# A change to a kernel

A Trainium2 kernel in raw Bass. Each change is traced through the code before it is run; then its result is given, and at the end why.

## The inputs

From the reference program:

~~~python
D_MODEL = 1024
BATCH = 1
SEQ = 128
DEPTH = 2
DEC_BATCH = 1
DEC_SEQ = 128
PAST_LEN = 128
GRID_W = 64
HEAD_DIM = 64
N_MOD = 6
RMS_EPS = 1e-6
N_ATTN_LAYERS = (DEPTH + 1) // 2
N_REC_LAYERS = DEPTH // 2
A_HEADS = D_MODEL // (2 * HEAD_DIM)
A_KV_HEADS = A_HEADS // 4
WINDOW = 128
ROPE_BASE = 10000.0
QBLK = 128
B_HEADS = D_MODEL // (2 * HEAD_DIM)
NA_ROWS = 8
NA_COLS = 16
C_DIM = D_MODEL // 2
C_SHORT = 3
C_EMB = 33
C_FFN = 64
HYENA_MIN_DECAY = math.log(1e-2) / 1.5
HYENA_MAX_DECAY = math.log(1e-2) / 0.3
D_KDIM = 128
D_VDIM = 128
D_HEADS = (D_MODEL // 2) // D_VDIM
D_CHUNK = 32
N_EXPERTS = 64
TOP_K = 8
D_EXPERT = 256
D_SHARED = 256
ROUTE_SCALE = 2.5
MOE_BLK = 128
A_Q = A_HEADS * HEAD_DIM
A_KV = A_KV_HEADS * HEAD_DIM
B_W = B_HEADS * HEAD_DIM
ATTN_SPLITS = (A_Q, A_KV, A_KV, B_W, B_W, B_W)
ATTN_IN = A_Q + 2 * A_KV + 3 * B_W
D_KTOT = D_HEADS * D_KDIM
D_VTOT = D_HEADS * D_VDIM
REC_SPLITS = (3 * C_DIM, D_KTOT, D_KTOT, D_KTOT, D_VTOT, D_VTOT)
~~~

The reference program's inputs, by name, type and shape:

~~~text
x_prompt: float32 [1, 128, 1024]
x_sample: float32 [1, 128, 1024]
cache_a_k: float32 [1, 1, 128, 2, 64]
cache_a_v: float32 [1, 1, 128, 2, 64]
cache_b_k: float32 [1, 1, 128, 8, 64]
cache_b_v: float32 [1, 1, 128, 8, 64]
state_d_fwd: float32 [1, 1, 4, 128, 128]
state_d_bwd: float32 [1, 1, 4, 128, 128]
c: float32 [1, 1024]
c_ctx: float32 [1024]
w_ada: float32 [2, 1024, 6144]
b_ada: float32 [2, 6144]
norm_mix: float32 [2, 1024]
norm_ffn: float32 [2, 1024]
w_in_attn: float32 [1, 1024, 2304]
w_out_attn: float32 [1, 1024, 1024]
sink_a: float32 [1, 8]
rpb_b: float32 [1, 8, 15, 31]
w_in_rec: float32 [1, 1024, 4096]
w_out_rec: float32 [1, 1024, 1024]
conv_w: float32 [1, 3, 1536]
conv_b: float32 [1, 1536]
filt_w1: float32 [1, 33, 64]
filt_b1: float32 [1, 64]
filt_w2: float32 [1, 64, 64]
filt_b2: float32 [1, 64]
filt_w3: float32 [1, 64, 64]
filt_b3: float32 [1, 64]
filt_freq: float32 [1, 64]
filt_w4: float32 [1, 64, 1024]
d_skip: float32 [1, 512]
lb_fwd: float32 [2, 512]
lb_bwd: float32 [2, 512]
norm_d: float32 [1, 128]
w_router: float32 [2, 1024, 64]
router_bias: float32 [2, 64]
w_gate: float32 [2, 64, 1024, 256]
w_up: float32 [2, 64, 1024, 256]
w_down: float32 [2, 64, 256, 1024]
ws_gate: float32 [2, 1024, 256]
ws_up: float32 [2, 1024, 256]
ws_down: float32 [2, 256, 1024]
final_norm: float32 [1024]
~~~

## The kernel

This version passes the check below. Parts that the changes do not touch are left out, as marked.

~~~python
from contextlib import ExitStack
import math
import numpy as np
import concourse.bass as bass
from concourse import mybir
F32 = mybir.dt.float32
BF16 = mybir.dt.bfloat16
I32 = mybir.dt.int32
U8 = mybir.dt.uint8
U32 = mybir.dt.uint32
ALU = mybir.AluOpType
ACT = mybir.ActivationFunctionType
AX = mybir.AxisListType.X
P = 128
D = 1024
KC = D // P
G = 2
NT = 4
# ... lines 19 to 21 left out
EPS = 1e-6
NE, FE = 64, 256
HD = 64
# ... lines 25 to 27 left out
GRID_W, NA_COLS = 64, 16
NHD = 4
# ... lines 30 to 34 left out
BIG = 1e30
# ... lines 36 to 41 left out
def constants():
    t = np.arange(P)
    out = {}
# ... lines 45 to 50 stand in the diff
        if back:
            u, x = P - 1 - u, P - 1 - x
        blocks = []
        for m in LEVELS:
            mid = (x // (2 * m)) * 2 * m + m
            blocks.append(np.where((x // m) % 2 == 1, (u >= mid) & (u <= x), (u > x) & (u < mid)))
        blocks.append(u <= x)
        return np.concatenate(blocks, axis=1)
# ... lines 59 to 80 left out
    pos = np.stack([t // GRID_W, t % GRID_W], axis=1)
# ... lines 82 to 84 left out
    cs = np.clip(col - NA_COLS // 2, 0, GRID_W - NA_COLS)
# ... lines 86 to 97 left out
    return (place, np.concatenate(list(out.values()), axis=1).astype(np.float32),
            np.concatenate(masks, axis=1).astype(np.float32))
def trunk_kernel(nc, A, out, place):
    stages = []
# ... lines 102 to 107 left out
    UNITS = [(0, True, hk, 0, 4) for hk in range(2)] + [(0, False, r, 0, 4) for r in range(2)]
    UNITS += [(1, True, hk, b, 2) for hk in range(2) for b in (0, 2)]
    UNITS += [(1, False, r, b, 2) for r in range(2) for b in (0, 2)]
    NU = len(UNITS)
# ... lines 112 to 124 left out
    for l in range(2):
        if l == 1:
            stages += [("hTmix1", 4)] + [(("gate", i, 1), 1) for i in range(8)]
            stages += [("proj1", 16), ("hyena", 6)]
            for g in range(G):
                stages += [(f"glaT{g}", 3)] + [(("E", g, n), 1) for n in range(8)]
                for lev in range(8):
                    stages += [(("S", g, lev), 1)]
                    stages += [(("E", g, 8 + 2 * lev + n), 1) for n in range(2)] if lev < 4 else []
# ... lines 134 to 145 stand in the diff
            return ctx.enter_context(nc.sbuf_tensor(name, shape, dt))
        def sem(name):
            return ctx.enter_context(nc.semaphore(name))
        ncst = max(b for _, b in place.values())
        cst = sb("cst", [P, ncst])
        lmask = sb("lmask", [P, 8 * P], U8)
        x = sb("x", [P, G, D])
        xn = sb("xn", [P, G, D])
        hT = sb("hT", [P, KC, G * P])
# ... lines 155 to 158 left out
        wk = big[:, 20480:32768]
        cvec = sb("cvec", [P, G, KC])
        csg = sb("csg", [P, G, KC])
        cT = sb("cT", [P, KC, ROWS])
        mod = sb("mod", [P, 2, 4, KC, G])
        gain = sb("gain", [P, 4, KC])
        wr = sb("wr", [P, KC, NE])
# ... lines 166 to 169 left out
        gx = sb("gx", [P, G, NU_E])
        rkg = sb("rkg", [P, G, NU_E, 4], BF16)
        cnt = sb("cnt", [P, NE])
        top = sb("top", [P, 8])
        onehot = sb("onehot", [P, 2, G, 2, CAP], BF16)
        back = sb("back", [P, G * P], BF16)
        sl = sb("sl", [P, 2])
        eint = sb("eint", [P, NX], I32)
# ... lines 178 to 184 stand in the diff
        banks = [ctx.enter_context(nc.psum_tensor(f"bank{i}", [P, 512], F32)) for i in range(8)]
        def cs(name, a=0, n=None):
            lo, hi = place[name]
            return cst[:, lo + a:(lo + a + n if n is not None else hi)]
        ident = cs("ident")
# ... lines 190 to 197 left out
        pbuf = wk[:, 5760:6784].rearrange("p (a n) -> p a n", a=2)
        pTbuf = wk[:, 6784:7808].rearrange("p (a n) -> p a n", a=2)
# ... lines 200 to 205 stand in the diff
        shf = wk[:, 6144:8192].rearrange("p (b a n) -> p b a n", b=2, a=2)
        hyt = wk[:, 8192:10240].rearrange("p (g a n) -> p g a n", g=G, a=2)
        hyp = wk[:, 6144:6656]
        spec = sb("spec", [P, 3, 512])
# ... lines 210 to 218 left out
        E = wk[:, 0:8192].rearrange("p (r h l t) -> p r h l t", r=2, h=NHD, l=8)
# ... lines 220 to 223 left out
        QK = hT[:, :, :].rearrange("p (b a h) t -> p b a (h t)", b=2, a=2)
# ... lines 225 to 227 left out
        hg = wk[:, 7168:7168 + 2 * KC * P].rearrange("p (b c t) -> p b c t", b=2, c=KC)
# ... lines 229 to 233 left out
        pick = wk[:, 11712:12096].rearrange("p (r k e) -> p r k e", r=NX, k=3)
        pe1 = wk[:, 12096:12224].rearrange("p (r e) -> p r e", r=NX)
# ... lines 236 to 241 stand in the diff
        fng = wk[:, 2048:3072]
        mm_done = sem("mm_done")
        ev_done = sem("ev_done")
        cst0_in, cst_in = sem("cst0_in"), sem("cst_in")
        x_in = sem("x_in")
# ... lines 247 to 261 left out
        dve_step, act_step, pool_step = sem("dve_step"), sem("act_step"), sem("pool_step")
        c_sig, c_ready = sem("c_sig"), sem("c_ready")
# ... lines 264 to 269 stand in the diff
        sh_gu, sh_sg, sh_h, sh_y = (sem(f"sh_{k}") for k in ("gu", "sg", "h", "y"))
        oh_ready, rk_ready = sem("oh_ready"), sem("rk_ready")
# ... lines 272 to 278 left out
        OV = [{k: sem(f"over{l}_{k}") for k in ("in", "gu", "sg", "step", "h", "y", "add")} for l in range(2)]
# ... lines 280 to 296 left out
        T = {k: n for n, k in enumerate(sequence)}
        order = [w_cols[name, l][i] for name, l, i in sequence]
        tile_job = []
        for name, l, i in sequence:
            if name == "ada":
                tile_job += [J["ada", i, l]]
# ... lines 303 to 309 stand in the diff
            eng.wait_ge(wt_in[n % 3], 16 * (n // 3 + 1))
        MB = [[banks[(J[f"pos{l}"] + 1 + i) % 8] for i in range(8)] for l in range(2)]
# ... lines 312 to 318 left out
        def fill(pe, j):
            if j >= 8:
                pe.wait_ge(ev_done, j - 7)
            return banks[j % 8]
        def take(eng, j):
            eng.wait_ge(mm_done, j + 1)
            if j:
                eng.wait_ge(ev_done, j)
            return banks[j % 8]
        def drained(eng, j):
            eng.wait_ge(ev_done, j + 1)
        def decayed(eng, lev, which, parts):
# ... lines 331 to 333 left out
            dst = QK[:, lev % 2, which, :].rearrange("p (h t) -> p h t", h=NHD)
            for src, r, k in parts:
                ins = eng.tensor_tensor(par(dst, k), par(glaT[:, src], k), par(E[:, r, :, lev - 1, :], k), ALU.mult)
# ... lines 337 to 339 left out
        def _(sp):
            sp.dma_start(cvec[:, 0, :], A["c_ctx"].rearrange("(p c) -> p c", c=KC)).then_inc(cvec_in, 16)
            sp.dma_start(cvec[:, 1, :], A["c"].rearrange("a (p c) -> (a p) c", c=KC)).then_inc(cvec_in, 16)
            def load_tiles(a, b, early=()):
                for n in range(a, b):
                    if n >= 3 and n - 3 not in early:
                        sp.wait_ge(mm_done, tile_job[n - 3] + 1)
                    sp.dma_start(slot(n), order[n]).then_inc(wt_in[n % 3], 16)
                    if n == 0:
                        sp.dma_start(cst[:, 0:early_cst], A["cst"][:, 0:early_cst]).then_inc(cst0_in, 16)
                    if n == 1:
                        sp.dma_start(x[:, 0, :], A["x_prompt"][0]).then_inc(x_in, 16)
                        sp.dma_start(x[:, 1, :], A["x_sample"][0]).then_inc(x_in, 16)
                    if n == 3:
                        sp.dma_start(cst[:, early_cst:], A["cst"][:, early_cst:]).then_inc(cst_in, 16)
            def load_gate_up(k, wg, wu, s):
                for i, w in enumerate((wg, wu)):
                    sp.dma_start(gu_slot[k][:, i], w.rearrange("(p c) f -> p c f", c=KC)).then_inc(s, 16)
            def load_down(k, wd, s):
                sp.dma_start(d_slot[k], wd.rearrange("(p c) n -> p c n", c=2)).then_inc(s, 16)
            def of(w, l, e):
                return A[w][l, bass.ds(e, 1)].rearrange("a k n -> (a k) n") if not isinstance(e, int) else A[w][l, e]
# ... lines 362 to 368 stand in the diff
                for e in (1, 2, 3, 0):
                    if e == 0:
                        sp.wait_ge(sh_gu, l + 1)
                    load_gate_up(e, of("w_gate", l, e), of("w_up", l, e), gu_in[l][e])
                    if e == 0:
                        sp.wait_ge(sh_y, l + 1)
                    load_down(e, of("w_down", l, e), d_in[l][e])
                def load_pair(p, j, ids):
                    sp.wait_ge(gu_done, l * NP + p - 1)
                    for q in range(2):
                        load_gate_up(2 * j + q, of("w_gate", l, ids[q]), of("w_up", l, ids[q]), gu_in[l][2 * j + q])
                    sp.wait_ge(y_filled, 2 * (l * NP + p - 1))
# ... lines 381 to 385 left out
                sp.wait_ge(res_ready, l + 1)
                load_pair(NP - 1, 0, [sp.value_load(eint[0:1, r:r + 1], min_val=0, max_val=NE - 1) for r in range(NX)])
                sp.wait_ge(flag_ready, l + 1)
                ov = OV[l]
                with sp.If(sp.value_load(flagi[0:1, 0:1], min_val=0, max_val=1) > 0):
                    sp.wait_ge(gu_done, (l + 1) * NP)
                    sp.wait_ge(y_filled, 2 * (l + 1) * NP)
                    with sp.Fori(0, NE) as e:
                        sp.wait_ge(ov["y"], 4 * e)
                        load_gate_up(0, of("w_gate", l, e), of("w_up", l, e), ov["in"])
                        load_down(0, of("w_down", l, e), ov["in"])
                    sp.wait_ge(ov["y"], 4 * NE)
# ... lines 398 to 404 stand in the diff
                return src.unsqueeze(0).to_broadcast([P, n])
# ... lines 406 to 409 left out
            for i, (w, l) in enumerate([("norm_mix", 0), ("norm_mix", 1), ("norm_ffn", 0), ("norm_ffn", 1)]):
                pool.dma_start(gain[:, i, :], A[w][l].rearrange("(p c) -> p c", c=KC)).then_inc(gain_in, 16)
# ... lines 412 to 424 left out
            pool.dma_start(wr[:, :, :], A["w_router"][0].rearrange("(p c) e -> p c e", c=KC)).then_inc(wr_in, 16)
            for h in range(8):
                for r in range(2):
                    src = bass.AP(A["rpb_b"].tensor, (h * 15 + 7 - r) * 31 + 15 - (GRID_W - 1), [[1, GRID_W], [31, 2], [1, GRID_W]])
                    pool.dma_start(nab_in[64 * r:64 * r + 64, h, :].rearrange("p (a k) -> p a k", a=2), src).then_inc(att_in, 16)
# ... lines 430 to 432 left out
            pool.dma_start(cv_b, A["cache_b_v"][0, 0].rearrange("t h d -> t (h d)")).then_inc(att_in, 16)
# ... lines 434 to 440 stand in the diff
            pool.dma_start(lb1[:, 0:512], row(A["lb_fwd"][1], 512)).then_inc(gla_in, 16)
# ... lines 442 to 446 left out
            for g in range(G):
                for b in range(3):
                    if n == 0:
                        drained(pool, J["proj1"] + 5)
# ... lines 451 to 459 left out
            def keys(g):
                for lev in range(1, 8):
                    if lev in (1, 5):
                        drained(pool, J["E", g, 7 if lev == 1 else 15])
                    if lev >= 3:
                        pool.wait_ge(mm_done, J["S", g, lev - 2] + 1)
                    decayed(pool, lev, 1, ((1, 0, 0), (2, 1, 1))).then_inc(k_ready, 1)
            keys(0)
            for r, o in enumerate(("new_d_fwd", "new_d_bwd")):
                drained(pool, J["tailS"] + r)
                pool.dma_start(out[o][0, 0].rearrange("h k v -> k h v"),
# ... lines 471 to 477 stand in the diff
                pool.dma_start(out[o][0], fin[:, g, :]).then_inc(y_out, 16)
            pool.wait_ge(kv_out, 64)
            pool.wait_ge(st_out, 32)
# ... lines 481 to 496 stand in the diff
                for g in range(G):
                    bk = fill(pe, j + g)
                    for c in range(KC):
                        mm = pe.matmul(bk[:, 0:w.shape[2]], hT[:, c, g * P:(g + 1) * P], w[:, c, :],
                                       start=(c == 0), stop=(c == KC - 1))
                    mm.then_inc(mm_done, 1)
            def project(stage, l, name, last_stage):
                drained(pe, last_stage)
                for i in range(len(w_cols[name, l])):
                    project_tile(J[stage] + 2 * i, T[name, l, i])
# ... lines 507 to 665 left out
            def gla(g):
# ... lines 667 to 710 left out
                mm.then_inc(mm_done, 1)
                if g == 0:
                    for r in range(2):
                        pe.matmul(fill(pe, J["tailE"] + r)[:, :], cs("tail", r * P, P), pr[:, CF + r * 512:CF + r * 512 + 512],
                                  start=True, stop=True).then_inc(mm_done, 1)
                    for r in range(2):
                        pe.wait_ge(ko_ready, r + 1)
                        bk = fill(pe, J["tailS"] + r)
                        for h in range(NHD):
# ... lines 720 to 733 stand in the diff
                        bk = fill(pe, J[f"tok{l}"] + 2 * g + half)
                        for i in range(4):
                            mm = pe.transpose(bk[:, i * P:(i + 1) * P], hT[:, 4 * half + i, g * P:(g + 1) * P], ident)
                        mm.then_inc(mm_done, 1)
            def positions(l):
                pe.wait_ge(mask_ready, l + 1)
                bk = fill(pe, J[f"pos{l}"])
                before, ones = cs("tail", P, P), cs("ones")
# ... lines 742 to 745 left out
                pe.matmul(bk[:, 2 * NE:3 * NE], ones, sel[:, 1, :], start=False, stop=True).then_inc(mm_done, 1)
            def dense_half(w2, bk):
                for f in range(2):
                    for c in range(KC):
                        w = w2[:, c, :].rearrange("p (j f) -> p f j", f=2)[:, f, :]
                        mm = pe.matmul(bk[:, f * 256:(f + 1) * 256], w, hT[:, c, :], start=(c == 0), stop=(c == KC - 1))
                return mm
            def dense_down(wd, outs, done, each):
                for i in range(4):
                    g, half = i // 2, i % 2
                    for f in range(2):
                        mm = pe.matmul(outs[i][:, :], hbd[:, f * 256 + g * P:f * 256 + (g + 1) * P],
                                       wd[:, f, half * 512:(half + 1) * 512], start=(f == 0), stop=(each and f == 1))
# ... lines 759 to 765 stand in the diff
                dense_half(gu_slot[0][:, 1], MB[l][2]).then_inc(sh_gu, 1)
            def shared_down(l):
                pe.wait_ge(sh_h, l + 1)
                pe.wait_ge(d_in[l][0], 16)
                pe.wait_ge(ev_done, J[f"pos{l}"] + 1)
                dense_down(d_slot[0], ACC[l], sh_y, False)
            def experts(l):
# ... lines 773 to 851 left out
                with pe.If(pe.value_load(flagi[0:1, 0:1], min_val=0, max_val=1) > 0):
                    pe.wait_ge(acc_read, l + 1)
                    with pe.Fori(0, NE) as e:
# ... lines 855 to 859 left out
                        pe.wait_ge(ov["add"], 4 * e)
                        dense_down(d_slot[0], ACC[l], ov["y"], True)
            for l in range(2):
                if l == 0:
                    before_attention()
                    attention()
                    ready = lambda g: drained(pe, AJ["v", NU - 1])
                else:
                    transposes("hTmix1", xn, lambda g: pe.wait_ge(xn_ready, 4 + g + 1))
                    kept_gates()
                    project("proj1", 1, "in", J["hTmix1"] + 3)
                    hyena()
                    gla(0)
# ... lines 873 to 881 stand in the diff
                experts(l)
        @block.scalar
        def _(act):
            steps = [0]
            def link(ins):
                steps[0] += 1
                ins.then_inc(act_step, 1)
# ... lines 889 to 917 stand in the diff
            def oT(l):
                for g in range(G):
                    for half in range(2):
                        j = J[f"oT{l}"] + 2 * g + half
                        bk = take(act, j)
                        act.activation(hT[:, 4 * half:4 * half + 4, g * P:(g + 1) * P],
                                       bk[:, :].rearrange("p (c t) -> p c t", c=4), ACT.Copy).then_inc(ev_done, 1)
            def softmaxes():
                for kind, u in ATT:
                    if kind == "ada":
                        copy_job(J["ada", u, 1], ab[u // 2 % 2][:, u % 2 * 512:u % 2 * 512 + 512])
                    if kind == "keep":
                        bk = take(act, J["keep", u, 1])
                        r = slice(2 * ROWS * u, 2 * ROWS * (u + 1))
                        act.activation(gsave[r, :], bk[r, :], ACT.Copy).then_inc(ev_done, 1)
# ... lines 933 to 941 left out
                    for i in range(n):
                        a = act.activation(pbuf[:, u % 2, i * w:(i + 1) * w], bk[:, i * w:(i + 1) * w], ACT.Exp,
                                           bias=s[:, 1, i:i + 1], accum_out=s[:, 2, i:i + 1])
# ... lines 945 to 952 left out
            def gla_gates():
                for g in range(G):
# ... lines 955 to 960 left out
                    act.activation(pr[:, 1024:1536], pr[:, CG:CG + 512], ACT.Sigmoid).then_inc(sg3_ready, 1)
# ... lines 962 to 965 left out
            def gla(g):
# ... lines 967 to 969 left out
                for n in range(16):
                    i, r, h = n // 8, n // 4 % 2, n % 4
                    bk = take(act, J["E", g, n])
                    act.activation(E[:, r, h, 4 * i:4 * i + 4, :].rearrange("p l t -> p (l t)"), bk[:, :],
                                   ACT.Exp).then_inc(ev_done, 1)
                if g == 0:
                    for r in range(2):
                        bk = take(act, J["tailE"] + r)
                        act.activation(QK[:, 1, r, :], bk[:, :], ACT.Exp).then_inc(ev_done, 1)
                    for r in range(2):
# ... lines 980 to 988 stand in the diff
            def tokens(l):
                for n in range(4):
                    act.wait_ge(mm_done, J[f"tok{l}"] + n + 1)
                    bk = banks[(J[f"tok{l}"] + n) % 8]
                    act.activation(xb[:, n // 2, 0, 4 * (n % 2):4 * (n % 2) + 4, :].rearrange("p c t -> p (c t)"), bk[:, :],
                                   ACT.Copy).then_inc(split_ready, 1)
            def dense_sigmoid(s, bk):
                act.activation(sgd, bk[:, :], ACT.Sigmoid).then_inc(s, 1)
            def experts(l):
# ... lines 998 to 1001 left out
                def half_a(p, b):
                    after(act, hga_filled, base + p + 1)
                    act.activation(hg[:, b, 0:4, :], tb[:, :].rearrange("p (c t) -> p c t", c=4), ACT.Copy).then_inc(hga_ev, 1)
# ... lines 1005 to 1007 left out
                def top_parts(p):
                    after(act, sl_ready, base + p + 1)
                    for half in range(2):
                        after(act, y_filled, 2 * (base + p) + half + 1)
                        act.activation(ysp[:, 0, half * 512:(half + 1) * 512], yb[half][:, :], ACT.Copy,
                                       scale=sl[:, 1:2]).then_inc(y1_ready, 1)
# ... lines 1014 to 1039 left out
            act.wait_ge(cvec_in, 32)
            act.activation(csg[:, :, :], cvec[:, :, :], ACT.Sigmoid).then_inc(c_sig, 1)
# ... lines 1042 to 1048 stand in the diff
                            act.wait_ge(farg_ready, i + 1)
                            act.activation(fact[:, 3, :], fact[:, 0, :], ACT.Sin).then_inc(hf_ready, 1)
                        elif kind == "spec":
                            copy_job(J["spec", i, 0], spec[:, i, :])
                        elif kind == "in" and i == 0:
                            for g in range(G):
                                bk = take(act, J["in", 0, 0] + g)
                                act.activation(proj[:, g, 0:512].rearrange("p (h k d) -> p k h d", k=2, d=HD),
                                               bk[:, :].rearrange("p (k h d) -> p k h d", k=2, d=HD), ACT.Copy).then_inc(ev_done, 1)
# ... lines 1058 to 1062 left out
                else:
# ... lines 1064 to 1068 left out
                    gla(0)
                    act.wait_ge(st_out, 32)
# ... lines 1071 to 1079 stand in the diff
            sumsq(9)
        @block.vector
        def _(dve):
            steps = [0]
            def link(ins):
                steps[0] += 1
                ins.then_inc(dve_step, 1)
                dve.wait_ge(dve_step, steps[0])
            def norm(n):
# ... lines 1089 to 1095 stand in the diff
                    dve.tensor_scalar(xn[:, g, :], x[:, g, :], st[:, 4 + g:5 + g], None, ALU.mult).then_inc(xn_ready, 1)
                else:
# ... lines 1098 to 1103 stand in the diff
            def ada_gate(i, l):
                bk = take(dve, J["gate", i, l])
                half, g = i // 2 % 2, i % 2
                dve.tensor_copy(gates[:, g, i // 4, half * 512:(half + 1) * 512], bk[:, :]).then_inc(ev_done, 1)
            def ada_mod(i, l):
                j = J["mod", i, l]
                for h in range(2):
                    bk = take(dve, j + h)
                    src = bk[:, :].rearrange("p (c q r) -> p c r q", c=4, q=NT)[:, :, 0:G, :]
                    dve.tensor_reduce(mod[:, l, i, 4 * h:4 * h + 4, :], src, AX, ALU.add).then_inc(ev_done, 1)
                if i % 2:
                    drained(dve, j + 1)
# ... lines 1116 to 1120 left out
                    dve.sem_inc(mod_ready, 1)
            def before_attention():
                for kind, i in PRE:
                    if kind == "ada":
                        ada_tile(i)
                    else:
                        ada_mod(i, 0)
# ... lines 1128 to 1133 stand in the diff
                    elif kind == "gate":
                        ada_gate(i, 0)
                    elif kind == "mod":
                        ada_mod(i, 0)
                    elif kind == "filt":
                        filter_layer(i)
                    elif kind == "filtw":
# ... lines 1141 to 1192 left out
            def attention():
# ... lines 1194 to 1220 left out
                def values(u):
                    g, is_a, half, b0, n = UNITS[u]
                    bk = take(dve, AJ["v", u])
                    dst = xn[:, g, 0:512].rearrange("p (k b d) -> p k b d", k=2, d=HD)[:, half, b0:b0 + n, :] if is_a else \
                        xn[:, g, 512:1024].rearrange("p (b r d) -> p r b d", r=2, d=HD)[:, half, b0:b0 + n, :]
                    dve.tensor_tensor(dst, bk[:, 0:n * HD].rearrange("p (b d) -> p b d", d=HD),
                                      att_st[:, u, 5, 0:n].unsqueeze(2).to_broadcast([P, n, HD]), ALU.mult).then_inc(ev_done, 1)
                for kind, u in ATT:
                    if kind == "s":
                        scores(u)
                    elif kind == "t":
                        bk = take(dve, AJ["t", u])
                        if u >= 2:
                            dve.wait_ge(mm_done, AJ["v", u - 2] + 1)
                        dve.tensor_copy(pTbuf[:, u % 2, :], bk[:, :]).then_inc(ev_done, 1)
                    elif kind == "v":
                        denominators(u)
                        values(u)
                    elif kind == "mod":
# ... lines 1240 to 1255 stand in the diff
                    ins = dve.max(out=best[:, g, :], in_=bi[:, g, :])
                link(ins)
                for g in range(G):
                    ins = dve.match_replace(out=sel[:, g, :], in_to_replace=best[:, g, :], in_values=bi[:, g, :], imm_value=-BIG)
                link(ins)
# ... lines 1261 to 1266 left out
                for g in range(G):
                    ins = dve.tensor_scalar(gx[:, g, 0:NE], gx[:, g, 0:NE], st[:, 12 + g:13 + g], 2.5, ALU.mult, ALU.mult)
# ... lines 1269 to 1280 left out
                link(dve.scalar_tensor_tensor(out=key, in0=key, scalar=1001.0, in1=cs("slot", 0, 3 * NE), op0=ALU.mult, op1=ALU.subtract))
# ... lines 1282 to 1297 left out
                link(dve.tensor_tensor(prod[:, :, 0, :], pe1, cs("slot", 0, NE).unsqueeze(1).to_broadcast([P, NX, NE]), ALU.mult))
# ... lines 1299 to 1301 left out
                link(dve.tensor_copy(rkg[:, :, :, 0], cs("tok").unsqueeze(2).to_broadcast([P, G, NU_E])))
# ... lines 1303 to 1324 left out
            def experts(l):
# ... lines 1326 to 1328 left out
                    dve.tensor_tensor(onehot[:, b], cs("slot", 0, CAP).unsqueeze(1).unsqueeze(1).to_broadcast([P, G, 2, CAP]),
                                      s1[:, :, bass.ds(e, 2)].unsqueeze(3).to_broadcast([P, G, 2, CAP]), ALU.is_equal).then_inc(oh_ready, 1)
# ... lines 1331 to 1339 left out
                def turned(p):
# ... lines 1341 to 1343 left out
                    for q in range(2):
                        r = slice(CAP * q, CAP * (q + 1))
                        a = 256 + 4 * q
                        ins = dve.tensor_scalar(sl[r, 1:2], tb[r, a + 1:a + 2], tb[r, a + 2:a + 3], tb[r, a + 3:a + 4], ALU.add, ALU.add)
                    ins.then_inc(sl_ready, 1)
                def low_parts(p):
# ... lines 1350 to 1354 left out
                    dve.tensor_scalar(back[:, :], cs("slot"), sl[:, 0:1], None, ALU.is_equal)
                    for half in range(2):
                        h = slice(half * 512, (half + 1) * 512)
                        after(dve, y2_ready, 2 * (base + p) + half + 1)
                        ins = dve.tensor_tensor(ysp[:, 2, h], rem[:, h], ysp[:, 1, h], ALU.subtract)
# ... lines 1360 to 1386 left out
                for g in range(G):
                    for half in range(2):
                        h = slice(half * 512, (half + 1) * 512)
                        tmp = xn[:, g, h]
                        ins = dve.tensor_tensor(tmp, acc[2 * g + half][:, :], gates[:, g, 1, h], ALU.mult)
# ... lines 1392 to 1399 left out
            def overflow(l):
                ov = OV[l]
                dve.wait_ge(flag_ready, l + 1)
                with dve.If(dve.value_load(flagi[0:1, 0:1], min_val=0, max_val=1) > 0):
# ... lines 1404 to 1424 left out
                    with dve.Fori(0, NE) as e:
                        dense_hidden(ov["sg"], e + 1, ov["step"], 5 * e + n + 1, ov["h"], MB[l][0], MB[l][1])
                        for i in range(4):
                            g, half = i // 2, i % 2
                            h = slice(half * 512, (half + 1) * 512)
                            tmp = xn[:, 0, 512:1024]
# ... lines 1431 to 1492 left out
            def gla(g):
# ... lines 1494 to 1516 left out
                if g == 1:
                    dve.wait_ge(mm_done, J["S", 1, 7] + 1)
                    for r in range(2):
                        ins = dve.tensor_tensor(QK[:, 0, r, :].rearrange("p (h t) -> p h t", h=NHD), glaT[:, 0],
# ... lines 1521 to 1534 left out
                dve.tensor_scalar(ms, ms, 1.0 / P, EPS, ALU.mult, ALU.add).then_inc(oss_ready, 1)
# ... lines 1536 to 1544 left out
            for g in range(G):
                dve.tensor_tensor(cT[:, :, g], cvec[:, g, :], csg[:, g, :], ALU.mult).then_inc(c_ready, 1)
            for l in range(2):
                if l == 0:
                    before_attention()
                    rope()
                    attention()
# ... lines 1552 to 1565 stand in the diff
                experts(l)
            norm(8)
            norm(9)
# ... lines 1569 to 1594 left out
~~~

## The check

Each version is built for the chip and then run in the instruction-level simulator with its race detector on. The run must end, and the outputs must be finite and agree with the reference within bounds. A version can fail by a data race, a semaphore race, a deadlock, NaN or inf, wrong values, a read of memory that it has not written, or a refusal by the build. The simulator fills memory that was never written with NaN and refuses most reads of bytes that still belong to an earlier tile.

## Change 1, to the kernel above

~~~diff
--- before.py
+++ after.py
@@ -45,6 +45,7 @@
     out["ident"] = np.eye(P)
     out["dup"] = np.repeat(np.eye(P)[:, 0:2 * N_ADA], 2, axis=1)
     out["dup"] = np.concatenate([out["dup"], np.zeros((P, ROWS))], axis=1)
+    out["pair"] = (t % NE)[:, None] == np.arange(NE)[None, :]
     out["fold"] = (t % ROWS)[:, None] == np.arange(ROWS)[None, :]
     def exponents(back):
         u, x = t[:, None], t[None, :]
@@ -134,12 +135,15 @@
                 stages += [(f"glaO{g}", 1)]
                 if g == 0:
                     stages += [("tailE", 2), ("tailS", 2)]
-        stages += [(f"oT{l}", 4), (f"out{l}", 4), (f"hTffn{l}", 4), (f"route{l}", 2), (f"tok{l}", 4), (f"pos{l}", 1)]
+        stages += [(f"oT{l}", 4), (f"outA{l}", 3), (f"hA{l}", 2), (f"outB{l}", 1)]
+        stages += [(("route", 0, l), 1), (f"hB{l}", 2), (("route", 1, l), 1), (f"rsum{l}", 2), (f"tok{l}", 4), (f"pos{l}", 1)]
     J, n_jobs = {}, 0
     for name, n in stages:
         J[name] = n_jobs
         n_jobs += n
     AJ = {(kind, u): J[kind, u, 1] for kind, u in ATT}
+    OUT = [(0, 0), (1, 0), (0, 1), (1, 1)]
+    OJ = [[J[f"outA{l}"], J[f"outA{l}"] + 1, J[f"outA{l}"] + 2, J[f"outB{l}"]] for l in range(2)]
     ctx = ExitStack()
     with ctx:
         def sb(name, shape, dt=F32):
@@ -178,7 +182,6 @@
         flagi = sb("flagi", [P, 1], I32)
         st = sb("st", [P, 32])
         sink = sb("sink", [P, 8])
-        att_st = sb("att_st", [P, NU, 6, 4])
         fsm = sb("fsm", [64, 4])
         nd = sb("nd", [P, P])
         gsave = sb("gsave", [P, 512])
@@ -200,6 +203,7 @@
         ck_a, cv_a = wk[:, 7808:7936], wk[:, 7936:8064]
         ck_b, cv_b = wk[:, 8064:8576], wk[:, 8576:9088]
         nab = wk[:, 9088:10112].rearrange("p (h k) -> p h k", h=8)
+        att_st = wk[:, 11264:11264 + NU * 24].rearrange("p (u k n) -> p u k n", u=NU, k=6)
         nab_in = wk[:, 10240:11264].rearrange("p (h k) -> p h k", h=8)
         PQA, PQB, SQA, SQR, SQB, PKB, SKB, CKB, PKA, SKA, CKA = 0, 4, 8, 12, 16, 20, 24, 28, 32, 33, 34
         convw = wk[:, 0:6144].rearrange("p (a n) -> p a n", a=4)
@@ -236,6 +240,7 @@
         split = xn
         prod = xn[:, 1, 0:2 * NX * NE].rearrange("p (r g e) -> p r g e", r=NX, g=G)
         rem = xn[:, 0, :]
+        lt = wk[:, 7168:7168 + G * P].rearrange("p (g t) -> p g t", g=G)
         hbd = wk[:, 9984:10496]
         sgd = wk[:, 10496:11008]
         fin = wk[:, 0:2048].rearrange("p (g n) -> p g n", g=G)
@@ -264,6 +269,7 @@
         mod_ready, row_zero, selg_ready = sem("mod_ready"), sem("row_zero"), sem("selg_ready")
         ssq_ready, ms_ready, rt_ready = sem("ssq_ready"), sem("ms_ready"), sem("rt_ready")
         xn_ready, x_ready = sem("xn_ready"), sem("x_ready")
+        xa_ready, half_ready, h2_ready = sem("xa_ready"), sem("half_ready"), sem("h2_ready")
         rot_ready, nab_ready = sem("rot_ready"), sem("nab_ready")
         negm_ready, exp_ready, o_ready = sem("negm_ready"), sem("exp_ready"), sem("o_ready")
         split_ready, tok_ready, mask_ready = sem("split_ready"), sem("tok_ready"), sem("mask_ready")
@@ -303,7 +309,7 @@
             elif name == "in":
                 tile_job += [J["proj1"] + 2 * i + 1 if l else J["in", i, 0] + 1]
             else:
-                tile_job += [J[f"out{l}"] + 2 * i + 1]
+                tile_job += [OJ[l][2 + i]]
         def slot(n):
             return wring[:, n % 3, :].rearrange("p (c n) -> p c n", c=KC)[:, :, 0:order[n].shape[2]]
         def tile_ready(eng, n):
@@ -362,7 +368,7 @@
             for l in range(2):
                 load_tiles(T["in", 1, 3] if l else 0, T["out", l, 1] + 1)
                 sp.wait_ge(mm_done, tile_job[T["out", l, 1]] + 1)
-                sp.wait_ge(x_ready, 2 * l + 1)
+                sp.wait_ge(xa_ready, 3 * (l + 1))
                 sp.wait_ge(kv_out, 64)
                 load_gate_up(0, A["ws_gate"][l], A["ws_up"][l], gu_in[l][0])
                 load_down(0, A["ws_down"][l], d_in[l][0])
@@ -398,7 +404,7 @@
                 if l == 0:
                     sp.wait_ge(gu_done, (l + 1) * NP)
                     load_tiles(T["in", 1, 0], T["in", 1, 3], early=range(T["in", 1, 0]))
-                    sp.wait_ge(x_ready, 2)
+                    sp.wait_ge(x_ready, 1)
         @block.gpsimd
         def _(pool):
             def row(src, n):
@@ -434,7 +440,7 @@
             drained(pool, J["in", 4, 0] + 1)
             for o, lo, n in (("new_a_k", KA, 128), ("new_a_v", VA, 128), ("new_b_k", KB, 512), ("new_b_v", VB, 512)):
                 pool.dma_start(out[o][0, 0].rearrange("t h d -> t (h d)"), proj[:, 0, lo:lo + n]).then_inc(kv_out, 16)
-            pool.wait_ge(x_ready, 2)
+            pool.wait_ge(x_ready, 1)
             pool.dma_start(wr[:, :, :], A["w_router"][1].rearrange("(p c) e -> p c e", c=KC)).then_inc(wr_in, 16)
             pool.dma_start(lb0[:, 0:512], row(A["lb_fwd"][0], 512)).then_inc(gla_in, 16)
             pool.dma_start(lb0[:, 512:1024], row(A["lb_bwd"][0], 512)).then_inc(gla_in, 16)
@@ -471,7 +477,7 @@
                                QK[:, 0, r, :].rearrange("p (h v) -> p h v", h=NHD)).then_inc(st_out, 16)
             pool.wait_ge(st_out, 32)
             keys(1)
-            pool.wait_ge(x_ready, 4)
+            pool.wait_ge(x_ready, 2)
             pool.dma_start(fng, row(A["final_norm"], D)).then_inc(fn_in, 16)
             for g, o in enumerate(("y_prompt", "y_sample")):
                 pool.wait_ge(xn_ready, 9 + g)
@@ -481,16 +487,28 @@
             pool.wait_ge(y_out, 32)
         @block.tensor
         def _(pe):
+            def turn_group(j0, v, g):
+                for half in range(2):
+                    bk = fill(pe, j0 + half)
+                    for i in range(4):
+                        mm = pe.transpose(bk[:, i * P:(i + 1) * P], v[:, g, :].rearrange("p (k c) -> p c k", c=KC)[:, 4 * half + i, :], ident)
+                    mm.then_inc(mm_done, 1)
             def transposes(stage, src, ready):
                 for g in range(G):
                     ready(g)
-                    for half in range(2):
-                        j = J[stage] + 2 * g + half
-                        bk = fill(pe, j)
-                        for i in range(4):
-                            v = src[:, g, :].rearrange("p (k c) -> p c k", c=KC)[:, 4 * half + i, :]
-                            mm = pe.transpose(bk[:, i * P:(i + 1) * P], v, ident)
-                        mm.then_inc(mm_done, 1)
+                    turn_group(J[stage] + 2 * g, src, g)
+            def project_out(l):
+                drained(pe, J[f"oT{l}"] + 3)
+                for k, (half, g) in enumerate(OUT):
+                    if k == 3:
+                        pe.wait_ge(xn_ready, 4 * l + 3)
+                        turn_group(J[f"hA{l}"], xn, 0)
+                    tile_ready(pe, T["out", l, half])
+                    bk = fill(pe, OJ[l][k])
+                    for c in range(KC):
+                        mm = pe.matmul(bk[:, :], hT[:, c, g * P:(g + 1) * P], slot(T["out", l, half])[:, c, :],
+                                       start=(c == 0), stop=(c == KC - 1))
+                    mm.then_inc(mm_done, 1)
             def project_tile(j, n):
                 tile_ready(pe, n)
                 w = slot(n)
@@ -720,14 +738,19 @@
                             c = slice(h * P, (h + 1) * P)
                             mm = pe.matmul(bk[:, c], pr[:, r * 512 + h * P:r * 512 + (h + 1) * P], v[:, c], start=True, stop=True)
                         mm.then_inc(mm_done, 1)
-            def route(l):
-                drained(pe, J[f"hTffn{l}"] + 3)
+            def route(g, l):
+                drained(pe, (J[f"hA{l}"], J[f"hB{l}"])[g] + 1)
                 pe.wait_ge(wr_in, 16 * (l + 1))
-                for g in range(G):
-                    bk = fill(pe, J[f"route{l}"] + g)
-                    for c in range(KC):
-                        mm = pe.matmul(bk[:, 0:NE], hT[:, c, g * P:(g + 1) * P], wr[:, c, :], start=(c == 0), stop=(c == KC - 1))
-                    mm.then_inc(mm_done, 1)
+                bk = fill(pe, J["route", g, l])
+                for c in range(KC):
+                    h = NE * (c % 2)
+                    mm = pe.matmul(bk[h:h + NE, 0:P], wr[:, c, :], hT[:, c, g * P:(g + 1) * P], start=(c < 2), stop=(c >= KC - 2))
+                mm.then_inc(mm_done, 1)
+            def route_sums(l):
+                for g in range(G):
+                    drained(pe, J["route", g, l])
+                    bk = fill(pe, J[f"rsum{l}"] + g)
+                    pe.matmul(bk[:, 0:NE], lt[:, g, :], cs("pair"), start=True, stop=True).then_inc(mm_done, 1)
             def tokens(l):
                 for g in range(G):
                     for half in range(2):
@@ -759,7 +782,7 @@
                     if each or i == 3:
                         mm.then_inc(done, 1)
             def shared_gate_up(l):
-                drained(pe, J[f"route{l}"] + 1)
+                drained(pe, J[f"rsum{l}"] + 1)
                 pe.wait_ge(gu_in[l][0], 32)
                 dense_half(gu_slot[0][:, 0], MB[l][1])
                 positions(l)
@@ -873,9 +896,12 @@
                     gla(1)
                     ready = lambda g: pe.wait_ge(o_ready, g + 1)
                 transposes(f"oT{l}", xn, ready)
-                project(f"out{l}", l, "out", J[f"oT{l}"] + 3)
-                transposes(f"hTffn{l}", xn, lambda g: pe.wait_ge(xn_ready, 4 * l + 2 + g + 1))
-                route(l)
+                project_out(l)
+                route(0, l)
+                pe.wait_ge(xn_ready, 4 * l + 4)
+                turn_group(J[f"hB{l}"], xn, 1)
+                route(1, l)
+                route_sums(l)
                 tokens(l)
                 shared_gate_up(l)
                 shared_down(l)
@@ -889,29 +915,39 @@
                 act.wait_ge(act_step, steps[0])
             def sumsq(n):
                 g = n % 2
-                act.wait_ge(x_ready, n // 2) if n >= 2 else act.wait_ge(x_in, 32)
                 if n >= 8:
-                    dst = fin[:, g, :]
+                    act.wait_ge(x_ready, 2)
+                elif n in (2, 6):
+                    act.wait_ge(xa_ready, 3 * (n // 4) + 1)
+                elif n >= 4:
+                    act.wait_ge(x_ready, n // 4)
                 else:
-                    dst = xn[:, g, :]
-                if 2 <= n < 8:
-                    stage = ["", "out0", "hTffn0", "out1"][n // 2]
-                    act.wait_ge(mm_done, J[stage] + 4)
+                    act.wait_ge(x_in, 32)
+                dst = fin[:, g, :] if n >= 8 else xn[:, g, :]
+                if n in (2, 6):
+                    act.wait_ge(mm_done, J[f"oT{n // 4}"] + 4)
+                elif n in (4, 5):
+                    act.wait_ge(mm_done, J["hB0"] + 2)
                 act.activation(dst, x[:, g, :], ACT.Square, accum_out=st[:, 2 * g:2 * g + 1]).then_inc(ssq_ready, 1)
+                root(n)
+            def root(n):
+                g = n % 2
                 act.wait_ge(ms_ready, n + 1)
                 act.activation(st[:, 2 * g + 1:2 * g + 2], st[:, 2 * g:2 * g + 1], ACT.Sqrt).then_inc(rt_ready, 1)
-            def to_hT(stage, l, which):
+            def sumsq_half(l, half):
+                act.wait_ge(xa_ready, 3 * l + 2 + half)
+                c = slice(half * 512, half * 512 + 512)
+                act.activation(xn[:, 1, c], x[:, 1, c], ACT.Square,
+                               accum_out=(st[:, 14:15], st[:, 2:3])[half]).then_inc((half_ready, ssq_ready)[half], 1)
+            def to_hT(j0, l, which, g, n_h2):
                 act.wait_ge(mod_ready, 2 * l + which + 1)
-                for g in range(G):
-                    for half in range(2):
-                        j = J[stage] + 2 * g + half
-                        bk = take(act, j)
-                        for i in range(4):
-                            c = 4 * half + i
-                            a = act.activation(hT[:, c, g * P:(g + 1) * P], bk[:, i * P:(i + 1) * P], ACT.Identity,
-                                               bias=mod[:, l, 2 * which, c, g:g + 1],
-                                               scale=mod[:, l, 2 * which + 1, c, g:g + 1])
-                        a.then_inc(ev_done, 1)
+                bk = take(act, j0)
+                for c in range(4):
+                    a = act.activation(hT[:, c, g * P:(g + 1) * P], bk[:, c * P:(c + 1) * P], ACT.Identity,
+                                       bias=mod[:, l, 2 * which, c, g:g + 1], scale=mod[:, l, 2 * which + 1, c, g:g + 1])
+                a.then_inc(ev_done, 1)
+                act.wait_ge(h2_ready, n_h2)
+                act.sem_inc(ev_done, 1)
             def copy_job(j, dst, n=512):
                 bk = take(act, j)
                 act.activation(dst, bk[:, 0:n], ACT.Copy).then_inc(ev_done, 1)
@@ -980,9 +1016,12 @@
                         copy_job(J["tailS"] + r, QK[:, 0, r, :])
                 act.wait_ge(oss_ready, g + 1)
                 act.activation(st[:, 8 + 4 * g:12 + 4 * g], st[:, 16 + 4 * g:20 + 4 * g], ACT.Sqrt).then_inc(oms_ready, 1)
-            def route(l):
-                for g in range(G):
-                    bk = take(act, J[f"route{l}"] + g)
+            def route(g, l):
+                bk = take(act, J["route", g, l])
+                act.activation(lt[:, g, :], bk[:, 0:P], ACT.Copy).then_inc(ev_done, 1)
+            def route_sums(l):
+                for g in range(G):
+                    bk = take(act, J[f"rsum{l}"] + g)
                     if l:
                         act.wait_ge(tok_ready, 4)
                     act.activation(rt[:, g, 0, :], bk[:, 0:NE], ACT.Sigmoid).then_inc(ev_done, 1)
@@ -1042,7 +1081,8 @@
             for l in range(2):
                 sumsq(4 * l)
                 sumsq(4 * l + 1)
-                to_hT(f"hTmix{l}", l, 0)
+                for g in range(G):
+                    to_hT(J[f"hTmix{l}"] + 2 * g, l, 0, g, 4 * l + g + 1)
                 if l == 0:
                     for kind, i in MID:
                         if kind == "filt":
@@ -1071,9 +1111,15 @@
                     gla(1)
                 oT(l)
                 sumsq(4 * l + 2)
-                sumsq(4 * l + 3)
-                to_hT(f"hTffn{l}", l, 1)
-                route(l)
+                sumsq_half(l, 0)
+                to_hT(J[f"hA{l}"], l, 1, 0, 4 * l + 3)
+                route(0, l)
+                sumsq_half(l, 1)
+                root(4 * l + 3)
+                act.activation(st[:, 15:16], cvec[:, 0, 0:1], ACT.Sigmoid)
+                to_hT(J[f"hB{l}"], l, 1, 1, 4 * l + 4)
+                route(1, l)
+                route_sums(l)
                 tokens(l)
                 experts(l)
             sumsq(8)
@@ -1089,7 +1135,10 @@
                 g = n % 2
                 s = st[:, 2 * g:2 * g + 1]
                 dve.wait_ge(ssq_ready, n + 1)
-                dve.tensor_scalar(s, s, 1.0 / D, EPS, ALU.mult, ALU.add).then_inc(ms_ready, 1)
+                if n in (3, 7):
+                    dve.scalar_tensor_tensor(out=s, in0=s, scalar=1.0 / D, in1=st[:, 14:15], op0=ALU.mult, op1=ALU.add).then_inc(ms_ready, 1)
+                else:
+                    dve.tensor_scalar(s, s, 1.0 / D, EPS, ALU.mult, ALU.add).then_inc(ms_ready, 1)
                 dve.wait_ge(rt_ready, n + 1)
                 link(dve.reciprocal(st[:, 4 + g:5 + g], st[:, 2 * g + 1:2 * g + 2]))
                 if n < 8:
@@ -1098,6 +1147,14 @@
                     dve.wait_ge(fn_in, 16)
                     dve.scalar_tensor_tensor(out=fin[:, g, :], in0=x[:, g, :], scalar=st[:, 4 + g:5 + g], in1=fng,
                                              op0=ALU.mult, op1=ALU.mult).then_inc(xn_ready, 1)
+            def to_hT(j, l, which, g):
+                dve.wait_ge(mm_done, j + 1)
+                bk = banks[j % 8]
+                for i in range(4):
+                    c = 4 + i
+                    ins = dve.tensor_scalar(hT[:, c, g * P:(g + 1) * P], bk[:, i * P:(i + 1) * P], mod[:, l, 2 * which + 1, c, g:g + 1],
+                                            mod[:, l, 2 * which, c, g:g + 1], ALU.mult, ALU.add)
+                ins.then_inc(h2_ready, 1)
             def ada_tile(i):
                 bk = take(dve, J["ada", i, 0])
                 dve.tensor_copy(ab[i // 2 % 2][:, i % 2 * 512:i % 2 * 512 + 512], bk[:, :]).then_inc(ev_done, 1)
@@ -1128,6 +1185,8 @@
                     if kind == "mod" and i == 0:
                         norm(0)
                         norm(1)
+                for g in range(G):
+                    to_hT(J["hTmix0"] + 2 * g + 1, 0, 0, g)
                 for kind, i in MID:
                     if kind == "ada":
                         ada_tile(i)
@@ -1240,16 +1299,29 @@
                         ada_mod(u, 1)
             def add_out(l):
                 drained(dve, J["gate", 7, l])
-                for i in range(4):
-                    bk = take(dve, J[f"out{l}"] + i)
-                    g, c = i % 2, slice((i // 2) * 512, (i // 2) * 512 + 512)
-                    tmp = wk[:, i * 512:(i + 1) * 512]
+                for k, (half, g) in enumerate(OUT):
+                    if k == 3:
+                        to_hT(J[f"hA{l}"] + 1, l, 1, 0)
+                    bk = take(dve, OJ[l][k])
+                    c = slice(half * 512, half * 512 + 512)
+                    tmp = wk[:, k * 512:(k + 1) * 512]
                     dve.tensor_tensor(tmp, bk[:, :], gates[:, g, 0, c], ALU.mult).then_inc(ev_done, 1)
-                    drained(dve, J[f"out{l}"] + i)
-                    link(dve.tensor_tensor(x[:, g, c], x[:, g, c], tmp, ALU.add))
-                dve.sem_inc(x_ready, 1)
+                    drained(dve, OJ[l][k])
+                    ins = dve.tensor_tensor(x[:, g, c], x[:, g, c], tmp, ALU.add)
+                    if k == 0:
+                        link(ins)
+                        continue
+                    ins.then_inc(xa_ready, 1)
+                    dve.wait_ge(xa_ready, 3 * l + k)
+                    if k == 1:
+                        norm(4 * l + 2)
+                    if k == 2:
+                        dve.wait_ge(half_ready, l + 1)
+                        link(dve.tensor_scalar(st[:, 14:15], st[:, 14:15], 1.0 / D, EPS, ALU.mult, ALU.add))
+                norm(4 * l + 3)
+                to_hT(J[f"hB{l}"] + 1, l, 1, 1)
             def top8(l):
-                drained(dve, J[f"route{l}"] + 1)
+                drained(dve, J[f"rsum{l}"] + 1)
                 sc, bi, best = rt[:, :, 0, :], rt[:, :, 1, :], st[:, 16:32].rearrange("p (g n) -> p g n", g=G)
                 link(dve.tensor_tensor(bi, sc, rbias[:, l, :].unsqueeze(1).to_broadcast([P, G, NE]), ALU.add))
                 for g in range(G):
@@ -1552,14 +1624,14 @@
                 else:
                     norm(4)
                     norm(5)
+                    for g in range(G):
+                        to_hT(J["hTmix1"] + 2 * g + 1, 1, 0, g)
                     kept_gates()
                     hyena()
                     gla_gates()
                     gla(0)
                     gla(1)
                 add_out(l)
-                norm(4 * l + 2)
-                norm(4 * l + 3)
                 top8(l)
                 tokens(l)
                 positions(l)
~~~

### Trace

1. Hunks in order.
- Adds constant `pair`, [128, 64].
- Stages become `outA`(3), `hA`(2), `outB`(1), route0, `hB`(2), route1, `rsum`(2). With `outA` at b: hA b+3, b+4; outB b+5; route0 b+6; hB b+7, b+8; route1 b+9; rsum b+10, b+11; tok b+12..15; pos b+16. `OUT` holds (half, g).
- `att_st` moves to `wk[:, 11264:11552]`; `lt` is `wk[:, 7168:7424]`.
- New semaphores `xa_ready`, `half_ready`, `h2_ready`.
- `tile_job` for out tile i becomes `OJ[l][2 + i]`.
- SP and pool waits on `x_ready` are renumbered; one becomes `xa_ready`.
- PE: `turn_group`, `project_out`, a transposed `route(g, l)`, `route_sums`.
- ACT: `sumsq` waits, `root`, `sumsq_half`, `to_hT` halved, `route`, `route_sums`, a dummy Sigmoid into `st[:, 15:16]`.
- DVE: `norm` for 3 and 7, new `to_hT`, rewritten `add_out`, `top8` wait.

2. Order of `hT` use in `project_out`. `OUT = [(0, 0), (1, 0), (0, 1), (1, 1)]` as (half, g): k=0,1 finish group 0, k=2,3 do group 1. hA (b+3, b+4) is issued before k=3. Its evacuation writes `hT[:, c, 0:128]`, which k=0,1 read. ACT `take(act, b+3)` waits mm_done ≥ b+4 and DVE waits mm_done ≥ b+5, both after those matmuls; matmuls complete in program order (the Trainium skill, PSUM — Partial Sum Buffer). k=3 reads only columns 128:256. hB evacuation waits mm_done ≥ b+8, after k=3 (b+5). Closed.

3. `xa_ready` counts. k=1,2,3 each increment, so 3 per layer; the DVE waits `3 * l + k`: 1,2,3 then 4,5,6. `sumsq(2)` waits 1, `sumsq(6)` waits 4: group 0 complete, with k=0 linked earlier. `sumsq_half(l, 0)` waits 3l+2 (k=2, x[:,1,0:512]); half 1 waits 3l+3. SP waits 3(l+1), which follows the last read of `tmp` in `wk[:, 1536:2048]`. These agree.

4. `x_ready`. Removed: `dve.sem_inc(x_ready, 1)` in `add_out`. The old values were 1 after add_out0, 2 after experts0, 3, 4; the increment after the experts is in lines left out. With one per layer: `sumsq(4), (5)` wait 1, `sumsq(8), (9)` wait 2, SP and pool 2→1 and 4→2. Every printed wait maps correctly.

5. Deadlock in the out phase? DVE k=1 then `norm(2)` needs ssq_ready 3. ACT `sumsq(2)` needs xa 1 and mm_done ≥ oT+4 = b, both met; `root(2)` needs ms_ready 3, given by the DVE. xn_ready reaches 3 and PE issues hA. DVE k=2: `take(b+2)` needs ev_done ≥ b+2, its own. It then waits half_ready 1 from `sumsq_half(0, 0)`, which needs xa 2, just given. ACT `to_hT(hA)`: take needs ev ≥ b+3, increments to b+4, waits h2_ready 3. DVE `to_hT(b+4)` needs only mm_done ≥ b+5, so h2 becomes 3 and ACT raises ev to b+5. DVE `take(b+5)` passes, ev b+6, xa 3. PE route0 needs ev ≥ b+5; ACT takes b+6 with ev ≥ b+6, then `sumsq_half(0, 1)`, ssq 4, `norm(3)`, `root(3)`, xn_ready 4, hB. No cycle appears.

6. `h2_ready` counts: mix0 1,2; hA0 3; hB0 4; mix1 5,6; hA1 7; hB1 8. ACT's `4 * l + g + 1`, `4 * l + 3`, `4 * l + 4` match. In `hTmix0`, the DVE `to_hT` comes after the PRE loop; if a PRE job stood after `hTmix0` in job order the DVE would block. The order is in lines left out.

7. `act.sem_inc(ev_done, 1)` directly after `a.then_inc(ev_done, 1)`, with only `act.wait_ge(h2_ready, n_h2)` between. Is the sequencer's increment ordered after the activations? The Trainium skill (PSUM — Partial Sum Buffer) warns that a sequencer instruction waits only for dispatch of earlier engine instructions, not for their completion. `h2_ready` comes from the DVE `to_hT`, which waits `mm_done ≥ j + 1` alone and nothing from ACT. ACT has no wait on ev_done ≥ j0+1 or `act_step` here. So at j0 = b+3, with ev at b+3, `sem_inc` can raise it to b+4 while the four activations are still reading bank (b+3)%8, and the `then_inc` then gives b+5. The value j0+1 can be met by either increment. Compare `ada_mod`, which puts `drained(dve, j + 1)` before its `dve.sem_inc(mod_ready, 1)`; the new code has no such line.

8. Who waits for ev_done = j0+1? `fill(pe, j0 + 8)` waits `j - 7` = j0+1. For hA: job b+11, rsum g=1; earlier waits `drained(pe, b+4)` (≥ b+5) and `drained(pe, b+9)` already cover it. For hB: j0+8 = b+15, after `drained(pe, b+9)`, covered too. For `hTmix`, j0+8 is a later job whose fill waits j0+1 exactly; PE has passed `fill` waits only up to j0 by then unless a `drained` stands between; in layer 1 `kept_gates()` follows `transposes("hTmix1")` before `project` drains, with gate jobs J+4..J+11, so J+8 waits ev ≥ J+1 and J+10 waits J+3. Those waits can be met by the `sem_inc` while ACT still reads that bank. The body of `kept_gates` and the layer 0 stages are left out. On the printed lines, the two increments are unordered and a wait lands between them.

9. DVE `to_hT` reads `mod[:, l, ...]` without a `mod_ready` wait. For `hTmix0` g=0, `mod` is the DVE's own write in `ada_mod`, with `drained(dve, j + 1)` for odd i; the linking lines 1116 to 1120 are left out. Bank reads: j+1 is a different bank from ACT's j. Both scalars are fp32 SBUF pointers, one PSUM input: legal.

10. `route`: lhsT `wr[:, c, :]` [128, 64], output `bk[0:64]` or `bk[64:128]`, `start=(c < 2)`. The two groups lie in different quadrants, which the skill's PSUM page treats as independent. `lt[p, t]` holds partial logits; `lt.T @ pair` sums rows e and e+64. All 128 partitions are written before `bk[:, 0:P]` is copied. The values are right.

11. `lt` bytes: ACT writes after `take`, PE reads after `drained(pe, J["route", g, l])`. `hg` overlaps at 7168 and is written in `experts`, after `shared_gate_up` drains rsum. SP expert loads start at xa 3(l+1), before `lt` is written; the location of `gu_slot` is left out. `att_st` 11264..11552 sits between `nab_in` and `pick` (11712).

12. `st`: 14 is written by ACT, scaled by the DVE after half_ready, linked before `norm(3)`. `st[:, 2:3]` is written after xa 3. In layer 1, `st[:, 12:16]` held gla roots for g=1, read before o_ready, long before xa 5. The dummy write to column 15 follows those on ACT. `sumsq_half` writes `xn[:, 1]` after xa 2, which follows job b+2 and so the oT transposes; hA reads `xn[:, 0]` only.

13. Tile reuse: tile 0 is last read at k=2 = `OJ[l][2]`, tile 1 at k=3. `tile_job` matches.

14. Weighing. Counts, deadlock, values and buffers close. The open fault is step 7: `then_inc(ev_done)` and `sem_inc(ev_done)` are unordered, first at `hTmix0` g=0, so a wait for j0+1 can be met by different increments. A bank race would follow from it, second. The forecast is a semaphore race on `ev_done`.

Verdict before the run: it fails with a semaphore race (chance of passing: 30 in 100).

### Result

The version failed with a semaphore race.

~~~text
SemaphoreRace: PE (I-2484) waits for semaphore $101 ev_done >= 141, which can be met by Activation (I-4359) (incremented it to 141) and also by Activation (I-4359) (incremented it to 141), Activation (I-4361) (incremented it to 142), Activation (I-4370) (incremented it to 144): on hardware the wait may pass after either.
~~~

## Trying a fix

Step 7 names the fault. I-4359 is likely the last activation of the `hTmix1` group 0 `to_hT` (`j0` = 140), raising `ev_done` to 141; I-4361 and I-4370 are likely the two groups' `act.sem_inc`. PE's wait for 141 fits step 8's `J+8` fill.

~~~diff
--- before.py
+++ after.py
@@ -947,4 +947,5 @@
                                        bias=mod[:, l, 2 * which, c, g:g + 1], scale=mod[:, l, 2 * which + 1, c, g:g + 1])
                 a.then_inc(ev_done, 1)
+                drained(act, j0)
                 act.wait_ge(h2_ready, n_h2)
                 act.sem_inc(ev_done, 1)
~~~

`drained(act, j0)` waits for `j0 + 1`, which only the activation can supply, so every `act.sem_inc` follows that increment, in all `to_hT` calls. The counts stay the same, and the DVE half needs nothing from this wait, so no cycle arises. The remaining risk is a second fault that the first one hid, in left-out lines that use `wk`, `st` or `hT`; the closed counts make a pass more likely than not. Chance of passing: 77 in 100.

The patched version passed the check.

The pass confirms that the wait placed ahead of `act.sem_inc` removes the race, which cures the fault; the patched version was not run on a chip. Both halves stay split over ACT and DVE, and the DVE half still waits for nothing from ACT. ACT gives up running ahead of its own four activations to the `h2_ready` wait. The new wait could equally stand after that one. Placing the ids in `hTmix1` was a guess over left-out stage lines, which the pass does not test.

## Why change 1 failed

The Trainium skill (PSUM — Partial Sum Buffer) states the rule: a sequencer instruction waits only for the dispatch of earlier engine instructions, not for their completion. Before the change each job in `to_hT` had one increment, attached to its last activation, and the next job's `take` waited for it.

A chip is exposed too: the same page reports a PSUM collision and wrong reads when a matmul writes a bank that ScalarE is reading (not run).

The trace in hindsight. Step 7 decided it, and step 8 named the likely waiter. Step 14 places the pair "first at `hTmix0` g=0"; the value 141 points more likely to `hTmix1`, but `J` is not printed. The patched version differs from the failing one by a single wait, so the doubts on PRE order (step 6), the `mod` read (step 9) and `gu_slot` against `lt` (step 11) did not fail in the simulator. Steps 4, 6, 8, 9, 11 and 12 rested partly on left-out lines. The bank race of step 14 follows from the same lines and goes with the repair.

To carry over. When a change adds a bare `sem_inc` to a counter that engine instructions also raise through `then_inc`, list every wait for the value between the two increments. For each that the waiting engine's earlier waits do not already cover, check that the `sem_inc` is ordered after the earlier instruction's completion, by a wait or an explicit drain on its own engine or through another engine, or else after the listed wait itself.
